# A change to a kernel

A Trainium2 kernel in Tile. Each change is traced through the code before it is run; then its result is given, and at the end why.

## The inputs

From the reference program:

~~~python
D_MODEL = 1024
BATCH = 1
SEQ = 1024
DEPTH = 2
GRID_W = 64
CTX_LEN = 256
Q_BLOCK = 128
ROPE_THETA = 10000.0
EPS = 1e-6
N_MOD = 6
MLA_HEADS = 8
MLA_NOPE = 64
MLA_ROPE = 32
MLA_V = 64
MLA_Q_RANK = 384
MLA_KV_RANK = 256
POOL_WINDOWS = (2, 4, 8, 16)
POOL_WIDTH = 512
POOL_GROUP = POOL_WIDTH // len(POOL_WINDOWS)
MIX0_IN = MLA_Q_RANK + MLA_KV_RANK + MLA_ROPE + POOL_WIDTH
MIX0_OUT = MLA_HEADS * MLA_V + POOL_WIDTH
GQA_HEADS = 8
GQA_KV_HEADS = 2
GQA_HEAD_DIM = 128
GQA_GROUP = GQA_HEADS // GQA_KV_HEADS
GQA_Q_W = GQA_HEADS * GQA_HEAD_DIM
GQA_KV_W = GQA_KV_HEADS * GQA_HEAD_DIM
D_FF = 2816
CONV_W = 3
N_EVEN = (DEPTH + 1) // 2
N_ODD = DEPTH // 2
kernel_name = 'hybrid_mla_pool_gqa_convffn_dit'
_drawn_inputs = setup_inputs
def setup_inputs(seed: int = 0) -> dict:
    key = jax.random.key(seed)
    ks = iter(jax.random.split(key, 32))
    D = D_MODEL
    def normal(shape, scale=1.0):
        return jax.random.normal(next(ks), shape, jnp.float32) * scale
    def gain(shape):
        return 1.0 + 0.05 * normal(shape)
    return {
        'x': normal((BATCH, SEQ, D)),
        'c': normal((BATCH, D)),
        'ctx': normal((BATCH, CTX_LEN, D)),
        'c_ctx': normal((D,)),
        'w_mod': normal((DEPTH, D, N_MOD * D), D ** -0.5),
        'b_mod': normal((DEPTH, N_MOD * D), 0.02),
        'mix0_w_in': normal((N_EVEN, D, MIX0_IN), D ** -0.5),
        'mla_g_q': gain((N_EVEN, MLA_Q_RANK)),
        'mla_w_uq': normal((N_EVEN, MLA_Q_RANK, MLA_HEADS * (MLA_NOPE + MLA_ROPE)), MLA_Q_RANK ** -0.5),
        'mla_g_kv': gain((N_EVEN, MLA_KV_RANK)),
        'mla_w_uk': normal((N_EVEN, MLA_KV_RANK, MLA_HEADS * MLA_NOPE), MLA_KV_RANK ** -0.5),
        'mla_w_uv': normal((N_EVEN, MLA_KV_RANK, MLA_HEADS * MLA_V), MLA_KV_RANK ** -0.5),
        'pool_w': normal((N_EVEN, len(POOL_WINDOWS), POOL_GROUP, POOL_GROUP), POOL_GROUP ** -0.5),
        'pool_scale': gain((N_EVEN, POOL_WIDTH)),
        'mix0_w_out': normal((N_EVEN, MIX0_OUT, D), MIX0_OUT ** -0.5),
        'gqa_w_in': normal((N_ODD, D, GQA_Q_W + 2 * GQA_KV_W), D ** -0.5),
        'gqa_g_q': gain((N_ODD, GQA_HEAD_DIM)),
        'gqa_g_k': gain((N_ODD, GQA_HEAD_DIM)),
        'gqa_w_out': normal((N_ODD, GQA_Q_W, D), GQA_Q_W ** -0.5),
        'ffn_w_up': normal((DEPTH, D, 2 * D_FF), D ** -0.5),
        'ffn_conv_w': normal((DEPTH, CONV_W, D_FF), CONV_W ** -0.5),
        'ffn_conv_b': normal((DEPTH, D_FF), 0.02),
        'ffn_w_down': normal((DEPTH, D_FF, D), D_FF ** -0.5),
        'g_final': gain((D,)),
    }
def setup_inputs(seed=0):
    import zlib
    import numpy as np
    out = dict(_drawn_inputs(seed))
    spreads = {}
    factors = {'ctx': 3.414,
     'mla_g_q': 8.0,
     'mla_g_kv': 5.288,
     'gqa_g_q': 8.0,
     'gqa_g_k': 8.0,
     'ffn_conv_b': 5.111}
    for name, (base, spread) in spreads.items():
        noise = np.random.default_rng([zlib.crc32(name.encode()), seed]).standard_normal(out[name].shape)
        drawn = base * np.exp(spread * noise) if base else spread * noise
        out[name] = __import__('jax').numpy.asarray(drawn.astype(out[name].dtype))
    for name, factor in factors.items():
        out[name] = (out[name] * factor).astype(out[name].dtype)
    return out
~~~

## The kernel

This version passes the check below. Parts that the changes do not touch are left out, as marked.

~~~python
import numpy as np
import concourse.bass as bass
import concourse.tile as tile
from concourse import mybir
F32 = mybir.dt.float32
F32R = mybir.dt.float32r
BF16 = mybir.dt.bfloat16
AF = mybir.ActivationFunctionType
ALU = mybir.AluOpType
AX = mybir.AxisListType
PSUM = bass.MemoryType.PSUM
D = 1024
NLAT = 1024
NCTX = 256
T = NLAT + NCTX
GRID_W = 64
EPS = 1e-6
# ... lines 18 to 23 stand in the diff
def f32(ap):
    return ap.bitcast(F32)
def backbone(tc, a):
    nc = tc.nc
    V, S, P, PE, dma = nc.vector, nc.scalar, nc.gpsimd, nc.tensor, nc.sync
    live = []
    def pool(name, bufs, side, space=None):
        kw = {} if space is None else {"space": space}
        if space is None:
            kw["side"] = side
        cm = tc.tile_pool(name=name, bufs=bufs, reuse_waits="tile", **kw)
        p = cm.__enter__()
        live.append(cm)
        def close():
            live.remove(cm)
            cm.__exit__(None, None, None)
        return p, close
    def mm3(out, pairs, first=True, last=True):
        n = 3 * len(pairs)
        i = 0
        for (wh, wl), (xh, xl) in pairs:
            for w, x in ((wh, xh), (wh, xl), (wl, xh)):
                PE.matmul(out, w, x, start=first and i == 0, stop=last and i == n - 1)
                i += 1
    cpool, _ = pool("const", 1, "left")
    ident = cpool.tile([128, 128], F32, name="ident")
# ... lines 50 to 61 stand in the diff
    V.memset(epst, EPS)
    wpool, _ = pool("w", 1, "left")
    def wsplit(src, n=1024, p=None, tag="w"):
        p = p or wpool
        raw = wpool.tile([128, 1024], F32, name="raw", tag="raw", bufs=2)
        dma.dma_start(raw[:, :n], src)
        hi = p.tile([128, 1024], F32R, name="whi", tag=tag + "h", bufs=2)
        lo = p.tile([128, 1024], F32R, name="wlo", tag=tag + "l", bufs=2)
        P.tensor_scalar(out=hi[:, :n], in0=raw[:, :n], scalar1=1.0, scalar2=0.0, op0=ALU.mult, op1=ALU.add)
        V.tensor_sub(lo[:, :n], raw[:, :n], f32(hi[:, :n]))
        return hi, lo
    def wk(w, k, m0=0, m1=128):
        return tuple(x[:, k * 128 + m0 : k * 128 + m1] for x in w)
    class Tmp:
        def __init__(self, p, **bufs):
            self.p, self.bufs = p, bufs
        def __call__(self, tag, n, dt=F32):
            t = self.p.tile([128, 512], dt, name=tag, tag=tag, bufs=self.bufs[tag])
            return t[:, :n]
        def pair(self, n):
            return self("hi", n, F32R), self("lo", n, F32R)
    def newton(v, ss, n, width, tmp, dst):
        S.activation(v, ss, AF.Identity, scale=1.0 / width, bias=epst[:, 0:1])
        ln = tmp("y", n)
        S.activation(ln, v, AF.Ln)
        S.activation(dst, ln, AF.Exp, scale=-0.5)
        V.tensor_mul(ln, dst, dst)
        V.scalar_tensor_tensor(out=v, in0=ln, scalar=-0.5, in1=v, op0=ALU.mult, op1=ALU.mult)
        V.scalar_tensor_tensor(out=dst, in0=v, scalar=1.5, in1=dst, op0=ALU.add, op1=ALU.mult)
# ... lines 91 to 111 stand in the diff
        PE.matmul(bank, ones, hi, start=True, stop=False)
        PE.matmul(bank, ones, lo, start=False, stop=True)
        newton(acc, bank, n, width, tmp, dst)
    def norm_mod(xs, n, m, first, tmp, psb, dsts):
        r = tmp("r", n)
        rms(xs, n, D, tmp, psb, r)
        for k, (x, (hi, lo)) in enumerate(zip(xs, dsts)):
# ... lines 119 to 149 stand in the diff
    hp, close_hp = pool("h0", 1, "left")
    def alloc_h(p, c, bufs):
        n = CH[c][1]
        if n == 512:
            return [tuple(p.tile([128, 512], F32R, name="h", tag="h", bufs=bufs) for _ in "hl") for _ in range(8)]
        res = []
        for _ in range(4):
            t = [p.tile([128, 2, 256], F32R, name="h", tag="h", bufs=bufs) for _ in "hl"]
            res += [tuple(x[:, j, :] for x in t) for j in (0, 1)]
        return res
    ps, close_ps = pool("psa", 1, None, PSUM)
# ... lines 161 to 167 stand in the diff
        xin[c] = []
        if c == 2:
            for k2 in range(4):
                t = xp.tile([128, 2, 256], F32, name="xin", tag="xin", bufs=4)
                dma.dma_start(t, a["xc"][:, 2 * k2 : 2 * k2 + 2, :])
                xin[c] += [t[:, 0, :], t[:, 1, :]]
        else:
            for k in range(8):
                if k % 2 == 0:
                    t2 = row(k // 2 % 2, name="xin")
                t = t2[:, k % 2 * 512 : k % 2 * 512 + 512]
                dma.dma_start(t, a["xl"][k, :, c0 : c0 + n])
# ... lines 180 to 199 stand in the diff
    d_kr = tc.dram_tile([2, 32, T], F32, name="d_kr")
    d_po = tc.dram_tile([4, 2, 128, T], F32, name="d_po")
    win = {}
    order = [4, 5, 6, 7, 8, 9, 3, 2, 1, 0]
    def getw(i):
# ... lines 205 to 213 stand in the diff
            c0, n = CH[c]
            xs = [raw[i][c] for i in m]
            r = tmp("r", n)
            rms(xs, n, width, tmp, psb, r)
            for i, x in enumerate(xs):
                V.scalar_tensor_tensor(out=x, in0=x, scalar=cols[:, gcol + i : gcol + i + 1], in1=r, op0=ALU.mult, op1=ALU.mult)
                hi, lo = (t[:, c0 : c0 + n] for t in parts[i])
                S.copy(hi, x)
                V.tensor_sub(lo, x, f32(hi))
    def rope_eo(e, o, c, dst, rows, keep):
        c0, n = CH[c]
        if c < 2:
            cs, sn = rt[:rows, 0, c0 : c0 + n], rt[:rows, 1, c0 : c0 + n]
            res = []
            for x, y, op in ((e, o, ALU.subtract), (o, e, ALU.add)):
# ... lines 229 to 231 left out
                P.tensor_tensor(out=r, in0=r, in1=r2, op=op)
                res.append(r)
        else:
            res = [e, o]
        for i, r in enumerate(res):
            hi, lo = (t[:rows] for t in tmp.pair(n))
            S.copy(hi, r)
# ... lines 239 to 244 stand in the diff
            prow = row(0, name="prow")
            P.memset(prow[:, 0:PADL], 0.0)
            P.memset(prow[:, PADL + NLAT : PADC], 0.0)
            P.memset(prow[:, PADC + NCTX : PADW], 0.0)
        if mt in range(4, 9):
            rr = row(mt % 2, name="lr")
            raw[mt] = {c: rr[:, CH[c][0] : CH[c][0] + CH[c][1]] for c in CH}
        for c in (0, 2, 1):
            c0, n = CH[c]
# ... lines 254 to 257 left out
            if mt < 4:
                o = PADL + c0 if c < 2 else PADC
                S.copy(prow[:, o : o + n], b)
            elif mt < 9:
                S.copy(raw[mt][c], b)
            else:
                rope_eo(b[0:32], b[32:64], c, lambda i, z: d_kr[z, 16 * i : 16 * i + 16, c0 : c0 + n], 32, 16)
        if mt == 5:
# ... lines 266 to 274 stand in the diff
            while step < wd:
                h0, h1 = (1, 0) if step == 1 else (step // 2, step // 2)
                nxt = row(1, name="psum")
                if step == 1:
                    P.tensor_add(nxt[:, 1:PADW], prow[:, 0 : PADW - 1], prow[:, 1:PADW])
                    lo_, hi_ = 1, PADW
                else:
                    P.tensor_add(nxt[:, lo_ + h0 : hi_ - h0], cur[:, lo_ : hi_ - 2 * h0], cur[:, lo_ + 2 * h0 : hi_])
                    lo_, hi_ = lo_ + h0, hi_ - h0
                cur, step = nxt, step * 2
            for s0, n in ((PADL, NLAT), (PADC, NCTX)):
                V.tensor_mul(cur[:, s0 : s0 + 8], cur[:, s0 : s0 + 8], edge[:, mt, 0:8])
                V.tensor_mul(cur[:, s0 + n - 8 : s0 + n], cur[:, s0 + n - 8 : s0 + n], edge[:, mt, 8:16])
                V.scalar_tensor_tensor(
# ... lines 289 to 310 stand in the diff
        c0, n = CH[c]
        xs = [tuple(t[:, c0 : c0 + n] for t in cq[k]) for k in range(3)]
        e, o = psb()[:, :n], psb()[:, :n]
# ... lines 314 to 321 stand in the diff
    kb, qb = [kq[0], kq[2]], [kq[1], kq[3]]
    wv = wsplit(a["wuv"])
    for t in range(10):
        t0 = t * 128
        b = psb()
        mm3(b, [((ckv[k][0][:, t0 : t0 + 128], ckv[k][1][:, t0 : t0 + 128]), tuple(x[:, k * 512 : k * 512 + 512] for x in wv)) for k in range(2)])
        b4 = b.rearrange("p (h d) -> p h d", d=64)
        for par in (0, 1):
            hi = vt[t][:, par::2, par * 64 : par * 64 + 64]
            lo = vt[t][:, par::2, 64 - par * 64 : 128 - par * 64]
            S.copy(hi, b4[:, par::2, :])
            V.tensor_sub(lo, b4[:, par::2, :], f32(hi))
    for i in (0, 1):
        for j in (0, 1):
            dma.dma_start(f32(kb[i][j][64:96, :]), d_kr[j])
    close_ps()
# ... lines 338 to 423 stand in the diff
            mm3(st[:, pc : pc + n], [(wk(w, k), tuple(t[:, c0 : c0 + n] for t in cq[k])) for k in range(3)])
        for c, pc in ((2, 1280), (0, 1536), (1, 2048)):
            c0, n = CH[c]
# ... lines 427 to 443 stand in the diff
                return (vt[t][:, h, :],)
            def done(q0, i=i, j=j):
                def f(out):
                    t = ap.tile([128, 256], F32, name="vlo", tag="vlo", bufs=1)
                    d0, s0 = i * 64, 64 - i * 64
                    S.copy(t[d0 : d0 + 64, :], out[s0 : s0 + 64, :])
                    V.tensor_add(al[j][d0 : d0 + 64, q0 : q0 + 256], out[d0 : d0 + 64, :], t[d0 : d0 + 64, :])
                return f
# ... lines 452 to 466 stand in the diff
    HB = 40
    def xs_of(c):
        c0, n = CH[c]
        return [xc[:, k, :] if c == 2 else xl[k][:, c0 : c0 + n] for k in range(8)]
    for k in range(8):
        dma.dma_start(xl[k], a["xl"][k])
    dma.dma_start(xc, a["xc"])
    ps, close_ps = pool("psd", 1, None, PSUM)
    def psb(name="b"):
        return ps.tile([128, 512], F32, name=name, tag="b", bufs=8)
    def project(ws, groups, ops, l):
        jobs = [(g, mt) for g in range(len(groups)) for mt in range(8)]
        got = {}
# ... lines 480 to 483 left out
        for i, (g, mt) in enumerate(jobs):
# ... lines 485 to 494 left out
    A = {}
    for c in (0, 2, 1):
        c0, n = CH[c]
        A[c] = alloc_h(hp, c, HB)
        for k in range(8):
            hi, lo = A[c][k]
            if k < 4:
                src = al[k][:, c0 : c0 + n]
                S.copy(hi, src)
                V.tensor_sub(lo, src, f32(hi))
            else:
                dma.dma_start(f32(hi), d_po[k - 4, 0, :, c0 : c0 + n])
# ... lines 507 to 514 stand in the diff
            for c in ((0, 2), (1,))[g]:
                H[c] = alloc_h(hp, c, HB)
                norm_mod(xs_of(c), CH[c][1], mod[0, 1 if c == 2 else 0], 3, tmp, psb, H[c])
# ... lines 518 to 524 stand in the diff
        def up(f, s):
            if f < NF and (f, s) not in W:
# ... lines 527 to 533 stand in the diff
        mods = list(mods)
        for f in range(NF):
            acts[f] = [row(f % 2, F32R, nm) for nm in ("ah", "al")]
            g = fp.tile([128, 1284], F32, name="g", tag="g", bufs=2)
            for z in (0, 1025) + ((1026, 1283) if 2 in chunks else ()):
                P.memset(g[:, z : z + 1], 0.0)
# ... lines 540 to 550 left out
            def mix(c):
                c0, n = CH[c]
# ... lines 553 to 562 left out
                S.copy(hi, s)
                V.tensor_sub(lo, s, f32(hi))
            if 2 in chunks:
                gate(0); up(f + 1, 0); gate(2); upper(0); upper(2); mix(2)
                down(f)
                gate(1); up(f + 1, 1); upper(1); mix(0); mix(1)
            else:
# ... lines 570 to 580 stand in the diff
                        mm3(b, [(wk(W[e, 2], d), tuple(x[:, c0 : c0 + n] for x in acts[e])) for e in (f - 1, f)])
# ... lines 582 to 593 stand in the diff
    close_xcp()
# ... lines 595 to 600 stand in the diff
    tmp = Tmp(tp, x=1, y=2, z=1, hi=2, lo=2, r=1)
    rc = tp.tile([128, NLAT], F32, name="rc")
    rs = tp.tile([128, NLAT], F32, name="rs")
    dma.dma_start(rc, a["rc"])
    dma.dma_start(rs, a["rs"])
    k1 = [[row(g, F32R, f"k1{g}{h}") for h in "hl"] for g in (0, 1)]
    qtiles = {}
    def q_of(h, c):
        if h < 4:
            return qx[h][:, CH[c][0] : CH[c][0] + CH[c][1]]
        if (h, c) not in qtiles:
            qtiles[h, c] = hp.tile([128, 512], F32, name="q", tag="h", bufs=HB)
        return qtiles[h, c]
    def rope1(b, c, gcol, dst, n):
        c0 = CH[c][0]
        t = tmp("y", n)
        V.scalar_tensor_tensor(out=t, in0=b, scalar=cols[:, gcol : gcol + 1], in1=rc[:, c0 : c0 + n], op0=ALU.mult, op1=ALU.mult)
        for d0 in (0, 64):
            s0 = 64 - d0
            V.scalar_tensor_tensor(
                out=dst[d0 : d0 + 64], in0=b[s0 : s0 + 64], scalar=cols[s0 : s0 + 64, gcol : gcol + 1],
                in1=rs[s0 : s0 + 64, c0 : c0 + n], op0=ALU.mult, op1=ALU.mult,
# ... lines 623 to 629 stand in the diff
    def kpart(g, c):
        c0, n = CH[c]
        b = psb("k")[:, :n]
        mm3(b, [(wk(win[8 + g], k), H[c][k]) for k in range(8)])
        r, t = tmp("r", n), tmp("z", n)
        if c < 2:
            rms([b], n, 128, tmp, psb, r)
            rope1(b, c, G1K, t, n)
            V.tensor_mul(t, t, r)
        else:
            rms([b], n, 128, tmp, psb, r)
            V.scalar_tensor_tensor(out=t, in0=b, scalar=cols[:, G1K : G1K + 1], in1=r, op0=ALU.mult, op1=ALU.mult)
# ... lines 642 to 678 stand in the diff
        b = psb("rt")
# ... lines 680 to 710 stand in the diff
    close_vp()
    ps, close_ps = pool("pse", 1, None, PSUM)
# ... lines 713 to 727 stand in the diff
            H[g] = alloc_h(hp, g, HB)
            norm_mod(xs_of(g), 512, mod[1, 0], 3, tmp, psb, H[g])
    close_n()
    ffn(1, H, (0, 1), ())
    tmp, close_n = norm_pool("n3")
    for c in (0, 1):
        c0, n = CH[c]
        r = tmp("r", n)
        xs = xs_of(c)
# ... lines 737 to 747 left out
def _rope(dim):
    rows = NLAT // GRID_W
# ... lines 750 to 755 left out
def layout(i):
# ... lines 757 to 790 left out
    edge = np.ones((4, 16), np.float32)
# ... lines 792 to 818 left out
~~~

## The check

Each version is built for the chip and then run in the instruction-level simulator with its race detector on. The run must end, and the outputs must be finite and agree with the reference within bounds. A version can fail by a data race, a semaphore race, a deadlock, NaN or inf, wrong values, a read of memory that it has not written, or a refusal by the build. The simulator fills memory that was never written with NaN and refuses most reads of bytes that still belong to an earlier tile. Tile gives a tile its slot at its first write; tiles of one tag take their slots in the order in which the code first writes them, while other ready work may be reordered; a deadlock over slots is found when the kernel is built.

## Change 1, to the kernel above

~~~diff
--- before.py
+++ after.py
@@ -18,6 +18,7 @@
 DFF = 2816
 NF = DFF // 128
 WINDOWS = (2, 4, 8, 16)
+LAG = 4
 CH = {0: (0, 512), 1: (512, 512), 2: (1024, 256)}
 PADL, PADC, PADW = 8, 8 + 1024 + 8, 1024 + 256 + 24
 GQ, GKV, PSC, G1Q, G1K, GFIN, NCOL = 0, 3, 5, 9, 10, 11, 19
@@ -50,12 +51,10 @@
     cols = cpool.tile([128, NCOL], F32, name="cols")
     bmod = cpool.tile([128, 2, 48], F32, name="bmod")
     convw = cpool.tile([128, 2, 4, NF], F32, name="convw")
-    edge = cpool.tile([128, 4, 16], F32, name="edge")
     ones = cpool.tile([128, 128], F32R, name="ones")
     sel = cpool.tile([128, 240], F32R, name="sel")
     epst = cpool.tile([128, 1], F32, name="epst")
     mod = {(l, w): cpool.tile([128, 48], F32, name=f"mod{l}{w}") for l in (0, 1) for w in (0, 1)}
-    rq = cpool.tile([128, 8, 8], F32, name="rq")
     V.memset(f32(ones), 1.0)
     V.memset(f32(sel), 0.0)
     V.memset(f32(sel[:, 112:128]), 1.0)
@@ -91,21 +90,13 @@
     def rms(xs, n, width, tmp, psb, dst):
         bank = psb("ss")[:, :n]
         acc = tmp("x", n)
-        acc2 = tmp("z", n) if len(xs) > 4 else None
         for j, x in enumerate(xs):
             if j == 0:
                 S.activation(acc, x, AF.Square)
-            elif j == 1 and acc2 is not None:
-                S.activation(acc2, x, AF.Square)
             else:
                 sq = tmp("y", n)
                 S.activation(sq, x, AF.Square)
-                if acc2 is not None and j in (3, 5):
-                    P.tensor_add(acc2, acc2, sq)
-                else:
-                    V.tensor_add(acc, acc, sq)
-        if acc2 is not None:
-            V.tensor_add(acc, acc, acc2)
+                (V if j >= len(xs) - 2 else P).tensor_add(acc, acc, sq)
         hi, lo = tmp.pair(n)
         S.copy(hi, acc)
         V.tensor_sub(lo, acc, f32(hi))
@@ -119,31 +110,51 @@
             sh = m[:, first * 8 + k : first * 8 + k + 1]
             sc = m[:, first * 8 + 8 + k : first * 8 + 9 + k]
             t = tmp("y", n)
-            V.scalar_tensor_tensor(out=t, in0=x, scalar=sc, in1=r, op0=ALU.mult, op1=ALU.mult)
-            S.activation(hi, t, AF.Identity, bias=sh)
-            V.scalar_tensor_tensor(out=lo, in0=t, scalar=sh, in1=f32(hi), op0=ALU.add, op1=ALU.subtract)
+            if k % 2 == 0:
+                V.scalar_tensor_tensor(out=t, in0=x, scalar=sc, in1=r, op0=ALU.mult, op1=ALU.mult)
+                S.activation(hi, t, AF.Identity, bias=sh)
+                V.scalar_tensor_tensor(out=lo, in0=t, scalar=sh, in1=f32(hi), op0=ALU.add, op1=ALU.subtract)
+            else:
+                P.tensor_mul(t, x, r)
+                P.tensor_scalar(out=t, in0=t, scalar1=sc, scalar2=sh, op0=ALU.mult, op1=ALU.add)
+                S.copy(hi, t)
+                V.tensor_sub(lo, t, f32(hi))
     rowp, _ = pool("row", 1, "left")
     def row(which, dt=F32, name="row"):
         return rowp.tile([128, PADW], dt, name=name, tag=f"row{which}", bufs=2)
-    modp, close_modp = pool("modp", 1, "right")
-    silc = [modp.tile([128, D], F32, name=f"silc{w}") for w in (0, 1)]
-    wmp, close_wmp = pool("wm", 1, "right")
-    for w in (0, 1):
-        dma.dma_start(silc[w], a["cvec"][w].partition_broadcast(128))
-        S.activation(silc[w], silc[w], AF.Silu)
     dma.dma_start(bmod, a["bmod"])
-    def mod_cols(p, l, n, k, whos):
-        wm = p.tile([128, D], F32, name="wm", tag="wm", bufs=2)
-        junk = p.tile([128, D], BF16, name="junk", tag="junk", bufs=1)
+    def tables(name):
+        tc.keep_in_program_order(S.preload_act_table_set(name))
+    def open_mod(name):
+        p, close = pool(name, 1, "right")
+        tables("silu_and_others")
+        sil = []
+        for w in (0, 1):
+            t = p.tile([128, D], F32, name=f"silc{w}")
+            dma.dma_start(t, a["cvec"][w].partition_broadcast(128))
+            S.activation(t, t, AF.Silu)
+            sil.append(t)
+        return p, sil, close
+    def mod_cols(l, n, k, whos):
         i = n * 8 + k
+        if i % 3 == 2:
+            wm = modp.tile([128, D], F32, name="wm", tag="wm", bufs=1)
+        else:
+            wm = wpool.tile([128, D], F32, name="wm", tag="raw", bufs=2)
         dma.dma_start(wm, a["wmod"][l, i])
         for j, w in enumerate(whos):
+            if j == len(whos) - 1:
+                out = wm
+            else:
+                out = modp.tile([128, D], BF16, name="junk", tag="junk", bufs=1)
             V.tensor_tensor_reduce(
-                out=wm if j == len(whos) - 1 else junk, in0=wm, in1=silc[w], op0=ALU.mult, op1=ALU.add,
+                out=out, in0=wm, in1=silc[w], op0=ALU.mult, op1=ALU.add,
                 scale=1.0, scalar=bmod[:, l, i : i + 1], accum_out=mod[l, w][:, i : i + 1],
             )
             if n in (1, 4):
                 P.tensor_scalar(out=mod[l, w][:, i : i + 1], in0=mod[l, w][:, i : i + 1], scalar1=1.0, scalar2=1.0, op0=ALU.mult, op1=ALU.add)
+    modp, silc, close_modp = open_mod("mod0")
+    tables("natural_log_exp_and_others")
     cqp, close_cqp = pool("cqp", 1, "left")
     cq = [[cqp.tile([128, T], F32R, name=f"cq{i}{h}") for h in "hl"] for i in range(3)]
     ckv = [[cqp.tile([128, T], F32R, name=f"ckv{i}{h}") for h in "hl"] for i in range(2)]
@@ -161,7 +172,7 @@
     def psb(name="b"):
         return ps.tile([128, 512], F32, name=name, tag="b", bufs=8)
     xp, close_xp = pool("xin", 1, "right")
-    tmp = Tmp(xp, x=1, z=1, y=3, hi=1, lo=1, r=1)
+    tmp = Tmp(xp, x=2, y=4, hi=1, lo=1, r=1)
     xin = {}
     for c in (0, 2, 1):
         c0, n = CH[c]
@@ -180,20 +191,25 @@
                 xin[c].append(t)
         if c == 0:
             for k in range(8):
-                mod_cols(wmp, 0, 0, k, (0, 1))
-                mod_cols(wmp, 0, 1, k, (0, 1))
+                mod_cols(0, 0, k, (0,))
+                mod_cols(0, 1, k, (0,))
                 if k == 0:
                     dma.dma_start(cols, a["cols"])
                     dma.dma_start(ident, a["ident"])
                     dma.dma_start(convw, a["convw"])
-                    dma.dma_start(edge, a["edge"])
     H = {}
     for c in (0, 2, 1):
         H[c] = alloc_h(hp, c, 40)
+        if c == 2:
+            for k in range(8):
+                mod_cols(0, 0, k, (1,))
+                mod_cols(0, 1, k, (1,))
         norm_mod(xin[c], CH[c][1], mod[0, 1 if c == 2 else 0], 0, tmp, psb, H[c])
     close_xp()
     tp, close_tp = pool("ta", 1, "right")
     tmp = Tmp(tp, x=2, y=2, hi=2, lo=2, r=1)
+    edge = tp.tile([128, 4, 16], F32, name="edge")
+    dma.dma_start(edge, a["edge"])
     rt = tp.tile([128, 2, NLAT], F32, name="rt")
     dma.dma_start(rt, a["rt"])
     d_qr = tc.dram_tile([4, 128, T], F32, name="d_qr")
@@ -205,9 +221,15 @@
         if i < len(order) and order[i] not in win:
             win[order[i]] = wsplit(a["win0"][order[i]])
     getw(0)
-    mods = [(0, n, k) for n in (3, 4, 2, 5) for k in range(8)]
+    mods = [(0, n, k) for n in (2, 3) for k in range(8)]
     raw = {}
-    pw = None
+    ph = tp.tile([128, 512], F32R, name="ph")
+    pl = tp.tile([128, 512], F32R, name="pl")
+    praw = wpool.tile([128, 1024], F32, name="raw", tag="raw", bufs=2)
+    dma.dma_start(praw[:, :512], a["pw"])
+    P.tensor_scalar(out=ph, in0=praw[:, :512], scalar1=1.0, scalar2=0.0, op0=ALU.mult, op1=ALU.add)
+    V.tensor_sub(pl, praw[:, :512], f32(ph))
+    pools = []
     d_parts = {}
     def lowrank(m, parts, width, gcol):
         for c in (0, 2, 1):
@@ -239,6 +261,21 @@
             V.tensor_sub(lo, r, f32(hi))
             dma.dma_start(dst(i, 0), f32(hi[:keep]))
             dma.dma_start(dst(i, 1), f32(lo[:keep]))
+    def pool_out(g, d):
+        for c in (0, 2, 1):
+            c0, n = CH[c]
+            o = PADL + c0 if c < 2 else PADC
+            b = psb()[:, :n]
+            hi, lo = tmp.pair(n)
+            S.copy(hi, d[:, o : o + n])
+            V.tensor_sub(lo, d[:, o : o + n], f32(hi))
+            mm3(b, [(wk((ph, pl), g), (hi, lo))])
+            hi, lo = tmp.pair(n)
+            sc = cols[:, PSC + g : PSC + g + 1]
+            S.activation(hi, b, AF.Identity, scale=sc)
+            V.scalar_tensor_tensor(out=lo, in0=b, scalar=sc, in1=f32(hi), op0=ALU.mult, op1=ALU.subtract)
+            dma.dma_start(d_po[g, 0, :, c0 : c0 + n], f32(hi))
+            dma.dma_start(d_po[g, 1, :, c0 : c0 + n], f32(lo))
     for idx, mt in enumerate(order):
         w = win[mt]
         if mt < 4:
@@ -266,9 +303,9 @@
             lowrank((4, 5), ckv, 256, GKV)
         if mt == 8:
             lowrank((6, 7, 8), cq, 384, GQ)
-        for _ in range(4):
+        for _ in range(2):
             if mods:
-                mod_cols(wmp, *mods.pop(0), (0, 1))
+                mod_cols(*mods.pop(0), (0, 1))
         if mt < 4:
             wd = WINDOWS[mt]
             cur, step = prow, 1
@@ -289,22 +326,9 @@
                     out=cur[:, s0 : s0 + n], in0=cur[:, s0 : s0 + n], scalar=1.0 / wd, in1=prow[:, s0 : s0 + n],
                     op0=ALU.mult, op1=ALU.subtract,
                 )
-            if pw is None:
-                pw = wsplit(a["pw"], 512)
-            for c in (0, 2, 1):
-                c0, n = CH[c]
-                o = PADL + c0 if c < 2 else PADC
-                b = psb()[:, :n]
-                hi, lo = tmp.pair(n)
-                S.copy(hi, cur[:, o : o + n])
-                V.tensor_sub(lo, cur[:, o : o + n], f32(hi))
-                mm3(b, [(wk(pw, mt), (hi, lo))])
-                hi, lo = tmp.pair(n)
-                sc = cols[:, PSC + mt : PSC + mt + 1]
-                S.activation(hi, b, AF.Identity, scale=sc)
-                V.scalar_tensor_tensor(out=lo, in0=b, scalar=sc, in1=f32(hi), op0=ALU.mult, op1=ALU.subtract)
-                dma.dma_start(d_po[mt, 0, :, c0 : c0 + n], f32(hi))
-                dma.dma_start(d_po[mt, 1, :, c0 : c0 + n], f32(lo))
+            pools.append((mt, cur))
+        if len(pools) > 1:
+            pool_out(*pools.pop(0))
     close_hp()
     we, wo = wsplit(a["weo"][0], 384), wsplit(a["weo"][1], 384)
     for c in (0, 2, 1):
@@ -314,8 +338,9 @@
         mm3(e, [(wk(we, k), xs[k]) for k in range(3)])
         mm3(o, [(wk(wo, k), xs[k]) for k in range(3)])
         rope_eo(e, o, c, lambda i, z: d_qr[2 * i + z, :, c0 : c0 + n], 128, 128)
+    pool_out(*pools.pop(0))
     close_tp()
-    close_wmp()
+    close_modp()
     ap, close_ap = pool("att0", 1, "right")
     vt = [ap.tile([128, 8, 128], F32R, name=f"v{t}") for t in range(10)]
     kq = [[ap.tile([128, T], F32R, name=f"{x}{i}{h}") for h in "hl"] for i in (0, 1) for x in "kq"]
@@ -338,86 +363,97 @@
     al = [row(j % 2, name=f"al{j}") for j in range(4)]
     psS, close_psS = pool("psS", 1, None, PSUM)
     class Attn:
-        def __init__(self, p, psp, half):
-            self.p, self.ps, self.half, self.pend = p, psp, half, None
-        def scores(self, qh, ql, kh, kl, q0, spans, sc):
+        def __init__(self, p, psp, half, lag):
+            self.p, self.ps, self.half, self.lag = p, psp, half, lag
+            self.slot, self.units, self.late = 0, [], None
+        def stage(self, qh, ql, kh, kl, q0, steps, sc, *weigh):
             st = self.ps.tile([128, 2560], F32, name="S", tag="S", bufs=1)
-            late = []
-            rows = []
-            for i, (base, pieces) in enumerate(spans):
-                tot = sum(w for _, _, w in pieces)
-                rows.append((i, base, tot))
-                for j, (pc, kc, w) in enumerate(pieces):
+            mx = [self.p.tile([128, 4], F32, name="mx", tag="mx", bufs=6) for _ in (0, 1)]
+            got = [0, 0]
+            probs = []
+            for pieces, maxima in steps:
+                for i, pc, kc, w in pieces:
                     qs = slice(q0 + i * 128, q0 + i * 128 + 128)
                     o = st[:, pc : pc + w]
                     PE.matmul(o, qh[:, qs], kh[:, kc : kc + w], start=True, stop=False)
                     PE.matmul(o, qh[:, qs], kl[:, kc : kc + w], start=False, stop=False)
                     PE.matmul(o, ql[:, qs], kh[:, kc : kc + w], start=False, stop=True)
-                    yield
-                    if i == 1 and j == 0:
-                        self.soft(st, rows[0], sc)
-                if i == 1:
-                    self.soft(st, rows[1], sc)
-        def soft(self, st, r, sc):
-            i, base, tot = r
-            s = st[:, base : base + tot]
-            mx = self.p.tile([128, 1], F32, name="mx", tag="mx", bufs=8)
-            V.reduce_max(mx, s, axis=AX.X)
-            scale, neg = sc(i)
-            V.tensor_scalar(out=mx, in0=mx, scalar1=neg, scalar2=-1.0 if neg is scale else 1.0, op0=ALU.mult, op1=ALU.mult)
-            pr = self.p.tile([128, T], F32, name="p", tag="p", bufs=4)
-            sm = self.p.tile([128, 1], F32, name="sm", tag="sm", bufs=8)
-            S.activation(pr[:, :tot], s, AF.Exp, scale=scale, bias=mx[:, 0:1], accum_out=sm[:, 0:1])
+                for i, pc, w, row in maxima:
+                    V.reduce_max(mx[i][:, got[i] : got[i] + 1], st[:, pc : pc + w], axis=AX.X)
+                    got[i] += 1
+                    if row:
+                        probs.append(self.soft(st[:, row[0] : row[1]], mx[i], got[i], *sc(i)))
+                self.slot += 1
+                if self.units and self.units[0][0] <= self.slot:
+                    self.unit()
+            self.weigh(probs, *weigh)
+        def soft(self, s, mx, pieces, scale, neg):
+            nb = mx[:, 2:3]
+            if pieces == 2:
+                V.tensor_scalar(out=nb, in0=mx[:, 0:1], scalar1=mx[:, 1:2], scalar2=neg, op0=ALU.max, op1=ALU.mult)
+            else:
+                V.tensor_scalar(out=nb, in0=mx[:, 0:1], scalar1=neg, scalar2=1.0, op0=ALU.mult, op1=ALU.mult)
+            n = s.shape[-1]
+            pr = self.p.tile([128, T], F32, name="p", tag="p", bufs=5)[:, :n]
+            sm = self.p.tile([128, 1], F32, name="sm", tag="sm", bufs=6)
+            S.activation(pr, s, AF.Exp, scale=scale, bias=nb, accum_out=sm[:, 0:1])
             V.reciprocal(sm, sm)
-            P.tensor_scalar(out=pr[:, :tot], in0=pr[:, :tot], scalar1=sm[:, 0:1], scalar2=1.0, op0=ALU.mult, op1=ALU.mult)
-            self.cur.append(pr)
+            P.tensor_scalar(out=pr, in0=pr, scalar1=sm[:, 0:1], scalar2=1.0, op0=ALU.mult, op1=ALU.mult)
+            return pr
         def weigh(self, probs, kts, pos, pv, done):
-            out = self.ps.tile([128, 256], F32, name="pv", tag="pv", bufs=1)
+            out = []
             n = len(kts)
-            todo = []
             for u in range(0, n, 2):
-                tb = self.ps.tile([128, 512], F32, name="T", tag="T", bufs=2)
-                for j in (0, 1):
-                    for i in (0, 1):
-                        c = pos(i, kts[u + j])
-                        PE.transpose(tb[:, (2 * j + i) * 128 : (2 * j + i) * 128 + 128], probs[i][:, c : c + 128], ident)
-                hi = self.half("th")
-                lo = self.half("tl")
-                S.copy(hi, tb)
-                V.tensor_sub(lo, tb, f32(hi))
-                todo.append((u, hi, lo))
-                yield
-                if len(todo) > 1:
-                    self.pvmm(out, pv, kts, *todo.pop(0), n)
-            while todo:
-                self.pvmm(out, pv, kts, *todo.pop(0), n)
-                yield
-            done(out)
-        def pvmm(self, out, pv, kts, u, hi, lo, n):
-            for j in (0, 1):
-                t = kts[u + j]
-                ms = pv(t)
-                h, l = hi[:, j * 256 : j * 256 + 256], lo[:, j * 256 : j * 256 + 256]
-                ops = [(ms[0], h), (ms[0], l)] + ([(ms[1], h)] if len(ms) > 1 else [])
-                for x, (st, mv) in enumerate(ops):
-                    PE.matmul(out, st, mv, start=(u + j == 0 and x == 0), stop=(u + j == n - 1 and x == len(ops) - 1))
-        def stage(self, sc_args, w_args):
-            self.cur = []
-            ga = self.scores(*sc_args) if sc_args else iter(())
-            gb = self.weigh(*self.pend) if self.pend else iter(())
-            la = lb = True
-            while la or lb:
-                la = la and next(ga, 0) is None
-                lb = lb and next(gb, 0) is None
-            self.pend = (self.cur,) + w_args if sc_args else None
-    LAT = ((0, ((0, 0, 512), (512, 512, 512), (1024, 1024, 256))), (1280, ((1280, 1024, 256), (1536, 0, 512), (2048, 512, 512))))
-    CTX = ((0, ((0, 1024, 256),)), (512, ((512, 1024, 256),)))
+                def first(u=u):
+                    if u == 0:
+                        out.append(self.ps.tile([128, 256], F32, name="pv", tag="pv", bufs=1))
+                    tb = self.ps.tile([128, 512], F32, name="T", tag="T", bufs=2)
+                    for j in (0, 1):
+                        for i in (0, 1):
+                            c = pos(i, kts[u + j])
+                            PE.transpose(tb[:, (2 * j + i) * 128 : (2 * j + i) * 128 + 128], probs[i][:, c : c + 128], ident)
+                    hi, lo = self.half("th"), self.half("tl")
+                    S.copy(hi, tb)
+                    V.tensor_sub(lo, tb, f32(hi))
+                    def second():
+                        for j in (0, 1):
+                            ms = pv(kts[u + j])
+                            h, l = hi[:, j * 256 : j * 256 + 256], lo[:, j * 256 : j * 256 + 256]
+                            ops = [(ms[0], h), (ms[0], l)] + ([(ms[1], h)] if len(ms) > 1 else [])
+                            for x, (st, mv) in enumerate(ops):
+                                PE.matmul(out[0], st, mv, start=(u + j == 0 and x == 0), stop=(u + j == n - 1 and x == len(ops) - 1))
+                        if u + 2 == n:
+                            done(out[0])
+                    return second
+                self.units.append((self.slot + self.lag, first))
+        def unit(self):
+            late = self.units.pop(0)[1]()
+            if self.late:
+                self.late()
+            self.late = late
+        def flush(self):
+            while self.units:
+                self.unit()
+            if self.late:
+                self.late()
+            self.late = None
+    LAT = (
+        ([(0, 0, 0, 512)], []),
+        ([(0, 512, 512, 512)], [(0, 0, 1024, None)]),
+        ([(0, 1024, 1024, 256), (1, 1280, 1024, 256)], [(0, 1024, 256, (0, 1280))]),
+        ([(1, 1536, 0, 512)], [(1, 1280, 768, None)]),
+        ([(1, 2048, 512, 512)], [(1, 2048, 512, (1280, 2560))]),
+    )
+    CTX = (([(0, 0, 1024, 256), (1, 512, 1024, 256)], [(0, 0, 256, (0, 256)), (1, 512, 256, (512, 768))]),)
     def lat_pos(i, t):
         return t * 128 if i == 0 else (256 + t * 128 if t < 8 else (t - 8) * 128)
-    at = Attn(ap, psS, lambda name: ap.tile([128, 512], F32R, name=name, tag=name, bufs=2))
+    at = Attn(ap, psS, lambda name: ap.tile([128, 512], F32R, name=name, tag=name, bufs=2), LAG)
     SC0 = 96 ** -0.5
+    wqk = {0: wsplit(a["wqk"][0], 640)}
+    in_order = tc.manual_schedule(engines={mybir.EngineType.PE})
+    in_order.__enter__()
     for j in range(4):
-        w = wsplit(a["wqk"][j], 640)
+        w = wqk.pop(j)
         st = psS.tile([128, 2560], F32, name="S", tag="S", bufs=1)
         for c, pc in ((0, 0), (1, 512), (2, 1024)):
             c0, n = CH[c]
@@ -427,17 +463,24 @@
             mm3(st[:, pc : pc + n], [(wk(w, 3 + k), tuple(t[:, c0 : c0 + n] for t in ckv[k])) for k in range(2)])
         for i in (0, 1):
             src = st[i * 64 : i * 64 + 64]
+            h = 2 * j + i
+            for z in (0, 1):
+                dma.dma_start(f32(qb[i][z][64:80, :]), d_qr[z, h * 16 : h * 16 + 16, :])
+                dma.dma_start(f32(qb[i][z][80:96, :]), d_qr[2 + z, h * 16 : h * 16 + 16, :])
             hi, lo = qb[i]
             S.copy(hi[0:64, :], src[:, 0:1280])
             V.tensor_sub(lo[0:64, :], src[:, 0:1280], f32(hi[0:64, :]))
+            if at.units:
+                at.unit()
             hi, lo = kb[i]
             for d0, s0, n in ((1024, 1280, 256), (0, 1536, 1024)):
                 S.copy(hi[0:64, d0 : d0 + n], src[:, s0 : s0 + n])
                 V.tensor_sub(lo[0:64, d0 : d0 + n], src[:, s0 : s0 + n], f32(hi[0:64, d0 : d0 + n]))
-            h = 2 * j + i
-            for z in (0, 1):
-                dma.dma_start(f32(qb[i][z][64:80, :]), d_qr[z, h * 16 : h * 16 + 16, :])
-                dma.dma_start(f32(qb[i][z][80:96, :]), d_qr[2 + z, h * 16 : h * 16 + 16, :])
+            if at.units:
+                at.unit()
+        at.flush()
+        if j < 3:
+            wqk[j + 1] = wsplit(a["wqk"][j + 1], 640)
         for i in (0, 1):
             h = 2 * j + i
             def pv(t, h=h):
@@ -452,15 +495,18 @@
             ops = tuple(x[0:96, :] for x in qb[i] + kb[i])
             for q0 in (1024, 0, 256, 512, 768):
                 if q0 == 1024:
-                    at.stage(ops + (q0, CTX, lambda i: (SC0, SC0)), ((8, 9), lambda i, t: (t - 8) * 128, pv, done(q0)))
+                    at.stage(*ops, q0, CTX, lambda i: (SC0, -SC0), (8, 9), lambda i, t: (t - 8) * 128, pv, done(q0))
                 else:
-                    at.stage(ops + (q0, LAT, lambda i: (SC0, SC0)), (tuple(range(10)), lat_pos, pv, done(q0)))
-    at.stage(None, None)
+                    at.stage(*ops, q0, LAT, lambda i: (SC0, -SC0), tuple(range(10)), lat_pos, pv, done(q0))
+    at.flush()
+    in_order.__exit__(None, None, None)
     close_psS()
     close_ap()
     close_cqp()
     xlp, _ = pool("x", 1, "left")
     xl = [xlp.tile([128, NLAT], F32, name=f"x{k}") for k in range(8)]
+    modp, silc, close_modp = open_mod("mod1")
+    tables("natural_log_exp_and_others")
     xcp, close_xcp = pool("xc", 1, "right")
     xc = xcp.tile([128, 8, NCTX], F32, name="xc")
     hp, close_hp = pool("h", 1, "left")
@@ -507,8 +553,10 @@
                 dma.dma_start(f32(lo), d_po[k - 4, 1, :, c0 : c0 + n])
     def norm_pool(name):
         np_, close = pool(name, 1, "right")
-        return Tmp(np_, x=2, z=2, y=4, hi=2, lo=2, r=2), close
+        return Tmp(np_, x=2, y=2, hi=1, lo=1, r=1), close
     tmp, close_n = norm_pool("n0")
+    for k in range(8):
+        mod_cols(0, 4, k, (0, 1))
     H = {}
     for g, mt in project(a["wout0"], ((0, 2), (1,)), A, 0):
         if mt == 7:
@@ -518,7 +566,7 @@
     close_n()
     def ffn(l, H, chunks, mods):
         fp, close_fp = pool(f"ffn{l}", 1, "right")
-        order = [c for c in (0, 2, 1) if c in chunks]
+        dp, close_dp = pool(f"dn{l}", 1, "right")
         width = 1284 if 2 in chunks else 1026
         G0 = {0: 1, 1: 513, 2: 1027}
         W = {}
@@ -527,7 +575,7 @@
                 W[f, s] = wsplit(a["wup"][l, 2 * f + s])
         def down(f):
             if (f, 2) not in W:
-                W[f, 2] = wsplit(a["wdn"][l, f], p=fp, tag="dn")
+                W[f, 2] = wsplit(a["wdn"][l, f], p=dp, tag="dn")
         up(0, 0)
         up(0, 1)
         acts = {}
@@ -570,11 +618,11 @@
                 gate(0); up(f + 1, 0); gate(1); upper(0); mix(0)
                 down(f)
                 up(f + 1, 1); upper(1); mix(1)
-            for _ in range(3):
+            for _ in range(4):
                 if mods:
-                    mod_cols(fp, *mods.pop(0))
+                    mod_cols(*mods.pop(0))
             if f % 2 == 1:
-                for c in order:
+                for c in chunks:
                     c0, n = CH[c]
                     for d in range(8):
                         b = psb("d")[:, :n]
@@ -582,12 +630,14 @@
                         x = xs_of(c)[d]
                         m = mod[l, 1 if c == 2 else 0]
                         V.scalar_tensor_tensor(out=x, in0=b, scalar=m[:, 40 + d : 41 + d], in1=x, op0=ALU.mult, op1=ALU.add)
+        close_dp()
         close_fp()
-    mods1 = [(1, n, k, (0, 1) if n < 2 else (0,)) for n in (0, 1, 2, 3, 4, 5) for k in range(8)]
+        tables("natural_log_exp_and_others")
+    mods1 = [(0, 5, k, (0, 1)) for k in range(8)] + [(1, n, k, (0, 1) if n < 2 else (0,)) for n in range(6) for k in range(8)]
     ffn(0, H, (0, 1, 2), mods1)
     tmp, close_n = norm_pool("n1")
     H = {}
-    for c in (0, 2, 1):
+    for c in (0, 1, 2):
         H[c] = alloc_h(hp, c, HB)
         norm_mod(xs_of(c), CH[c][1], mod[1, 1 if c == 2 else 0], 0, tmp, psb, H[c])
     close_n()
@@ -595,6 +645,7 @@
     close_modp()
     vp, close_vp = pool("v1", 1, "right")
     v1 = [[vp.tile([128, 256], F32R, name=f"v1{t}{h}") for h in "hl"] for t in range(10)]
+    rq, nrq = (vp.tile([128, 8, 8], F32, name=n) for n in ("rq", "nrq"))
     qlp, close_qlp = pool("q1", 1, "right")
     qx = [qlp.tile([128, NLAT], F32, name=f"q1{h}") for h in range(4)]
     tp, close_tp = pool("tb", 1, "right")
@@ -623,7 +674,7 @@
             )
         P.tensor_add(dst, dst, t)
     win = {}
-    order = [8, 9] + list(range(8))
+    order = [0, 1, 8, 9, 2, 3, 4, 5, 6, 7]
     def getw(i):
         if i < len(order) and order[i] not in win:
             win[order[i]] = wsplit(a["win1"][order[i]])
@@ -642,37 +693,45 @@
         hi, lo = (x[:, c0 : c0 + n] for x in k1[g])
         S.copy(hi, t)
         V.tensor_sub(lo, t, f32(hi))
+    ssq = {c: psb("ssq") for c in (0, 1)}
+    def qpart(h, c):
+        b = psb("q")
+        mm3(b, [(wk(win[h], k), H[c][k]) for k in range(8)])
+        sq, (hi, lo) = tmp("y", 512), tmp.pair(512)
+        S.activation(sq, b, AF.Square)
+        P.tensor_scalar(out=hi, in0=sq, scalar1=1.0, scalar2=0.0, op0=ALU.mult, op1=ALU.add)
+        V.tensor_sub(lo, sq, f32(hi))
+        st = sel[:, 112 - 16 * h : 240 - 16 * h]
+        PE.matmul(ssq[c], st, hi, start=h == 0, stop=False)
+        PE.matmul(ssq[c], st, lo, start=False, stop=h == 7)
+        rope1(b, c, G1Q, q_of(h, c), 512)
     getw(0)
     getw(1)
-    for c in (0, 2, 1):
-        for g in (0, 1):
-            kpart(g, c)
-    wv = [wsplit(a["wv1"][i]) for i in (0, 1)]
-    for t in (0, 1, 2, 3, 8, 9, 4, 5, 6, 7):
-        c = 2 if t > 7 else t // 4
+    qpart(0, 0)
+    qpart(1, 0)
+    qpart(0, 1)
+    getw(2)
+    qpart(1, 1)
+    getw(3)
+    for c in (0, 1, 2):
+        kpart(0, c)
+    wv = [wsplit(a["wv1"][0])]
+    for c in (0, 1, 2):
+        kpart(1, c)
+    wv.append(wsplit(a["wv1"][1]))
+    for t in range(10):
+        c = t // 4
         t0 = t * 128 - CH[c][0]
         b = psb("v")[:, :256]
         mm3(b, [(tuple(x[:, t0 : t0 + 128] for x in H[c][k]), tuple(x[:, (k % 4) * 256 : (k % 4) * 256 + 256] for x in wv[k // 4])) for k in range(8)])
         hi, lo = v1[t]
         S.copy(hi, b)
         V.tensor_sub(lo, b, f32(hi))
-    ssq = {c: psb("ssq") for c in (0, 1)}
-    getw(2)
-    for h in range(8):
-        for c in (0, 1):
-            n = 512
-            b = psb("q")
-            mm3(b, [(wk(win[h], k), H[c][k]) for k in range(8)])
-            if c == 0:
-                getw(h + 3)
-            sq, (hi, lo) = tmp("y", n), tmp.pair(n)
-            S.activation(sq, b, AF.Square)
-            P.tensor_scalar(out=hi, in0=sq, scalar1=1.0, scalar2=0.0, op0=ALU.mult, op1=ALU.add)
-            V.tensor_sub(lo, sq, f32(hi))
-            st = sel[:, 112 - 16 * h : 240 - 16 * h]
-            PE.matmul(ssq[c], st, hi, start=h == 0, stop=False)
-            PE.matmul(ssq[c], st, lo, start=False, stop=h == 7)
-            rope1(b, c, G1Q, q_of(h, c), n)
+    getw(4)
+    for h in range(2, 8):
+        qpart(h, 0)
+        getw(h + 3)
+        qpart(h, 1)
     for c in (0, 1):
         r = tmp("r", 512)
         newton(tmp("x", 512), ssq[c], 512, 128, tmp, r)
@@ -680,31 +739,43 @@
         for i in range(4):
             PE.transpose(b[:, i * 128 : i * 128 + 128], r[:, i * 128 : i * 128 + 128], ident)
         S.activation(rq[:, 4 * c : 4 * c + 4, :], b.rearrange("p (i h z) -> p i h z", i=4, z=16)[:, :, :, 0], AF.Copy, scale=128 ** -0.5)
+        P.tensor_scalar(out=nrq[:, 4 * c : 4 * c + 4, :], in0=rq[:, 4 * c : 4 * c + 4, :], scalar1=-1.0, scalar2=1.0, op0=ALU.mult, op1=ALU.mult)
     close_ps()
     close_tp()
     ap, close_ap = pool("att1", 1, "right")
     psS, close_psS = pool("psS1", 1, None, PSUM)
     def half(name):
         return hp.tile([128, 512], F32R, name=name, tag="h", bufs=HB)
-    at = Attn(ap, psS, half)
-    ot = {(h, c): hp.tile([128, 512], F32, name="o", tag="h", bufs=HB) for h in range(8) for c in (0, 1)}
-    for h in range(8):
-        g = h // 4
+    at = Attn(ap, psS, half, LAG)
+    A = {c: [None] * 8 for c in (0, 1)}
+    def qsplit(h):
         qp = [wpool.tile([128, NLAT], F32R, name=f"q{z}", tag=f"w{z}", bufs=2) for z in "hl"]
         for c in (0, 1):
             hi, lo = (x[:, 512 * c : 512 * c + 512] for x in qp)
             P.tensor_scalar(out=hi, in0=q_of(h, c), scalar1=1.0, scalar2=0.0, op0=ALU.mult, op1=ALU.add)
             V.tensor_sub(lo, q_of(h, c), f32(hi))
-            for q0 in (512 * c, 512 * c + 256):
-                def done(out, h=h, q0=q0):
-                    S.copy(ot[h, q0 // 512][:, q0 % 512 : q0 % 512 + 256], out)
-                def pv(t, g=g):
-                    return tuple(x[:, g * 128 : g * 128 + 128] for x in v1[t])
-                def sc(i, h=h, q0=q0):
-                    s = rq[:, q0 // 128 + i, h : h + 1]
-                    return s, s
-                at.stage((hi, lo, k1[g][0], k1[g][1], q0 % 512, LAT, sc), (tuple(range(10)), lat_pos, pv, done))
-    at.stage(None, None)
+        return qp
+    qs = {0: qsplit(0)}
+    in_order = tc.manual_schedule(engines={mybir.EngineType.PE})
+    in_order.__enter__()
+    for h in range(8):
+        g = h // 4
+        for q0 in (0, 256, 512, 768):
+            if q0 == 512 and h < 7:
+                qs[h + 1] = qsplit(h + 1)
+            def done(out, h=h, c=q0 // 512, o=q0 % 512):
+                if A[c][h] is None:
+                    A[c][h] = (half("oh"), half("ol"))
+                hi, lo = (x[:, o : o + 256] for x in A[c][h])
+                S.copy(hi, out)
+                V.tensor_sub(lo, out, f32(hi))
+            def pv(t, g=g):
+                return tuple(x[:, g * 128 : g * 128 + 128] for x in v1[t])
+            def sc(i, h=h, t=q0 // 128):
+                return rq[:, t + i, h : h + 1], nrq[:, t + i, h : h + 1]
+            at.stage(*qs[h], *k1[g], q0, LAT, sc, tuple(range(10)), lat_pos, pv, done)
+    at.flush()
+    in_order.__exit__(None, None, None)
     close_psS()
     close_ap()
     close_qlp()
@@ -713,15 +784,6 @@
     def psb(name="b"):
         return ps.tile([128, 512], F32, name=name, tag="b", bufs=8)
     tmp, close_n = norm_pool("n2")
-    A = {}
-    for c in (0, 1):
-        A[c] = []
-        for h in range(8):
-            hi = hp.tile([128, 512], F32R, name="oh", tag="h", bufs=HB)
-            lo = hp.tile([128, 512], F32R, name="ol", tag="h", bufs=HB)
-            S.copy(hi, ot[h, c])
-            V.tensor_sub(lo, ot[h, c], f32(hi))
-            A[c].append((hi, lo))
     H = {}
     for g, mt in project(a["wout1"], ((0,), (1,)), A, 1):
         if mt == 7:
~~~

### Trace

1. Hunks, in order.
 - `LAG = 4` is new. `edge` and `rq` leave `cpool`; `edge` goes to pool "ta", `rq`/`nrq` to `vp`.
 - `rms` drops `acc2` and tag z, and adds on GpSimd except for the last two.
 - `norm_mod` sends odd k through GpSimd.
 - `open_mod`/`mod_cols` use `silc`, `wm` and `junk`, plus the "raw" slots of `wpool`. Activation tables are preloaded.
 - Layer 0: the mod columns are split by `whos`. `ph`/`pl` replace `pw`, and `pool_out` runs one trip late through `pools`.
 - `Attn` is rewritten: a queue of units with `self.slot` and `lag`; tags S (1), pv (1), T (2), p (5), mx (6), sm (6); PE under `manual_schedule`.
 - The layer 0 loop prefetches `wqk` and runs units between the copies.
 - Later: mod1, smaller norm pools, pool `dn`, H allocated in order 0, 1, 2, `qpart`, `nrq`, `qsplit`, and A written directly by `done`.

2. `rms` and `norm_mod`. With 8 inputs, j = 1..5 add on P and j = 6, 7 on V, all on the SBUF tiles `acc` and `sq`. With `[b]` from PSUM only the Square activation reads the bank. Odd k does `P.tensor_mul(t, x, r)`, where x is SBUF. GpSimd therefore gets no PSUM operand. The value x·r·sc+sh matches the even path.

3. Mod columns. Who writes each column before its read? n = 0, 1 for w=0 come at c == 0, and for w=1 under `if c == 2:` before that `norm_mod`. `mods` holds 16 entries and ten trips pop 2 each, so n = 2, 3 complete. n = 4 is written right after `norm_pool("n0")`. n = 5 is first in `mods1`: four at f=0 and four at f=1, ahead of the `f % 2 == 1` block that reads `m[:, 40 + d ...]`. All 56 entries fit in NF=22 trips of 4. Every column has its writer.

4. `pool_out`. mt = 3, 2, 1, 0 append (mt, cur). After mt=2 item 3 is popped, after mt=1 item 2, after mt=0 item 1, and item 0 after the rope loop. Does a later row tile need the slot of an unread `cur`? For mt=2 the "psum" tiles use tag row1, bufs 2, while `cur` of mt=3 holds one slot. wd=8 has three trips: nxt1 takes the free slot, and nxt2 needs another while `cur` of mt=3 and nxt1 are both live. That depends on which WINDOWS entry applies: mt=3 has wd=16 (4 trips), mt=2 has wd=8. nxt2 is written from nxt1, so both row1 slots are needed beside the pending one. The order test is made in step 5.

5. Tag row1 at mt=2: `row(1, name="psum")` appears to be the only tag in the loop. A third live tile would need the release of mt=3's `cur`, which is read in `pool_out(3, …)` after mt=2's chain in program order. Those reads (S.copy, V.tensor_sub) depend only on mt=3 data and the free tmp slots, and no manual order binds S, V or P here, so a ready instruction may be scheduled ahead. The chain closes only through reordering, since the copies are independent of nxt2. This leaves a risk, not a certainty.

6. Score layout. LAT row 0 fills columns 0–1280 and row 1 fills 1280–2560. Maxima are 0–1024 and 1024–1280, then 1280–2048 and 2048–2560, so each column is covered once. Bank 2 takes both 256-wide groups in sequence, each complete before the next `start=True`; the Trainium skill's PSUM page says a start clears bits, not data. Signs: `neg` is -SC0 or `nrq`, and `nb` = max·neg. S takes 5 banks, T 2, pv 1: eight in all.

7. Closures. `first(u=u)` owns its `hi, lo`; `out` is per `weigh`; `done` runs at u+2 == n. The next pv tile is first written in `second` of its u=0, after the old `done` was issued. th/tl need two slots: `second(u)` precedes `first(u+2)`. These are sound.

8. Do five "p" slots suffice when PE is held in program order? Run j=0, i=0 from slot 0; LAT has 5 steps and 5 units, CTX has 1 and 1.
 - CTX: slot 1; its unit is due at 5.
 - LAT1: slots 2–6; the CTX unit runs at 5; its own units are due at 10.
 - LAT2: slots 7–11; L1u0, u1 run at 10, 11; its units are due at 15.
 - LAT3: slots 12–16; L1u2..u4 run at 12–14, L2u0, u1 at 15, 16; due at 20. Its first probability tile is made in the step of slot 14, when L1's two, L2's two and this one make 5. It fits.
 - LAT4: slots 17–21; L2u2..u4 run at 17–19, L3u0, u1 at 20, 21; due at 25. Again at most 5.

9. There is no flush between i=0 and i=1: `at.flush()` sits only before the `for i` loop and after the j loop. The next stage is CTX of i=1. Its single step makes both `soft` calls before `self.slot` becomes 22. Live tiles: L3 two (u2, u3, u4 still to come), L4 two, CTX two, so 6 against `bufs=5`. The second CTX tile C1 needs L3's first tile. That tile is read by `probs[i][:, c : c + 128]` in every unit, u4 included.

10. Where is L3u4 in the PE stream? Slot 22: CTX scores, then L3u2. Slot 23: first LAT scores of i=1, then L3u3. Slot 24: second LAT scores (columns 512–1023), then L3u4. The LAT scores write a new S tile with `bufs=1`, which needs the CTX S tile released, hence the Exp that reads st[512:768] into C1. The cycle:
 - LAT scores wait for S, held until Exp(C1) has read it;
 - Exp(C1) waits for a p slot, held until the L3u4 transposes;
 - the L3u4 transposes stand behind the LAT scores on PE.
 Could bank-wise release help? Slot 23 writes bank 0 only, but slot 24 writes bank 1, where C1's scores lie, and still precedes L3u4. The cycle stays.

11. Could the scheduler lift L3u4 ahead? `tc.manual_schedule(engines={mybir.EngineType.PE})` wraps the whole loop; by its name and `in_order` it fixes PE to code order, so no. The old version had no such block.

12. Remaining places. Layer 1 has no CTX stage, so its pattern stays at 5. H takes 16+16+8 = 40 slots; q of heads 4–7 take 8, freed by H[2] after v tiles 8 and 9. A reaches 32 tiles while q tiles drain in `qsplit`. `rq`/`nrq` live in `vp`, closed after attention. Nothing there comes earlier.

13. Weighing: step 10 is a closed cycle over tags p and S and the PE order, certain at the first i=0 to i=1 passage and independent of timing. Step 5 is only possible, and would be the same kind. A slot deadlock is found when the kernel is built, so it should precede any numeric result. The forecast is deadlock.

Verdict before the run: it deadlocks (chance of passing: 7 in 100).

### Result

The version deadlocked.

~~~text
DeadlockException: Deadlock detected!
Tile wm_6353 (needed by I-6354, InstDMACopy from kernel.py::144) is waiting for a slot of tag 'raw' of pool 'w' (bufs=2); all of that tag's slots are held by raw_4275, wm_6346.
Tile whi_4277 (needed by I-4279, InstTensorScalarPtr from kernel.py::69) is waiting for a slot of tag 'wh' of pool 'w' (bufs=2); all of that tag's slots are held by whi_2277, whi_3277.
Tile S_2666 (needed by I-2669, InstMatmult from kernel.py::378) is waiting for a slot of tag 'S' (without tag= or offset=, a tile's tag is its name) of pool 'psS' (bufs=1); all of that tag's slots are held by S_2630.
Tile p_2648 (needed by I-2650, InstActivation from kernel.py::399) is waiting for a slot of tag 'p' (without tag= or offset=, a tile's tag is its name) of pool 'att0' (bufs=5); all of that tag's slots are held by p_2462, p_2506, p_2568, p_2612, p_2641.
If the tiles on a line above must be live at the same time, raise bufs= for their tag or give some of them another tag.
  line 877, in kernel: nc = build(arrays)
  line 871, in build: with tile.TileContext(nc) as tc:
~~~

## Trying a fix

Steps 9 and 10 found this fault. `p_2648` is the second CTX tile of i=1; `p_2462`, `p_2506`, `p_2568`, `p_2612` and `p_2641` are the five before it. `S_2666` is the next LAT stage's S, waiting for CTX's `S_2630`. The 'wh' and 'raw' lines fit later work queued behind.

~~~diff
--- before.py
+++ after.py
@@ -395,5 +395,5 @@
                 V.tensor_scalar(out=nb, in0=mx[:, 0:1], scalar1=neg, scalar2=1.0, op0=ALU.mult, op1=ALU.mult)
             n = s.shape[-1]
-            pr = self.p.tile([128, T], F32, name="p", tag="p", bufs=5)[:, :n]
+            pr = self.p.tile([128, T], F32, name="p", tag="p", bufs=self.nprob)[:, :n]
             sm = self.p.tile([128, 1], F32, name="sm", tag="sm", bufs=6)
             S.activation(pr, s, AF.Exp, scale=scale, bias=nb, accum_out=sm[:, 0:1])
@@ -449,4 +449,5 @@
         return t * 128 if i == 0 else (256 + t * 128 if t < 8 else (t - 8) * 128)
     at = Attn(ap, psS, lambda name: ap.tile([128, 512], F32R, name=name, tag=name, bufs=2), LAG)
+    at.nprob = 6
     SC0 = 96 ** -0.5
     wqk = {0: wsplit(a["wqk"][0], 640)}
@@ -748,4 +749,5 @@
         return hp.tile([128, 512], F32R, name=name, tag="h", bufs=HB)
     at = Attn(ap, psS, half, LAG)
+    at.nprob = 5
     A = {c: [None] * 8 for c in (0, 1)}
     def qsplit(h):
~~~

Recounting i=1 gives L3, L4 and CTX six tiles at slot 22; L3 leaves at 24, and L4, CTX and the next LAT again make six at slot 27, never seven. Layer 1 stays at five. The sixth slot costs 5120 bytes per partition in att0, where the printed pools sum to about 222,800 bytes, below the roughly 227,500 of att1. Space and a second fault hidden behind this one are the remaining risks; a pass is likelier than not. Chance of passing: 77 in 100.

The patched version passed the check.

The run confirms that six p slots in layer 0 and five in layer 1 let the build finish; the patched version was not run on a chip. The patch cures the fault and adds no order. It keeps `LAG = 4` and gives up 5120 bytes per partition in `att0`, since CTX tiles of 256 columns still take 1280-wide slots. The pool sums were not tested separately. The printed code shows no other place to mend.

## Why change 1 failed

The rule is that a slot returns only after the last use of its tile, here a PE read, and under a fixed PE order that read must not stand behind work that needs the slot. It comes from the message and the code's `bufs`. Before the change one stage was pending in `self.pend`, so two stages held at most four probability tiles in `bufs=4`, and no `manual_schedule` bound PE.

On a chip. The build stops while the instructions are being ordered, so no program exists and nothing reaches a chip.

The trace in hindsight. The forecast was right. Steps 8 to 11 decided it: six probability tiles against five slots, with the cycle over p, S and the PE order. The message lists the p and S waits and their holders; the PE order comes from the code.

Step 7 is false where it says "`second(u)` precedes `first(u+2)`". In `unit`, the next unit's `first` runs before `self.late()`, so `first(u+2)` comes first and `second(u)` precedes only `first(u+4)`. Two th/tl slots still suffice.

Step 11 took the meaning of `manual_schedule` from its name; the message agrees with that reading. Step 5's row1 doubt stands in code that the patched version keeps, and that version builds, so the doubt does not stop the build. Step 12's layer 1 slot counts are likewise unchanged there.

To carry over. When work is delayed by a lag queue under a fixed engine order, count the live tiles of each tag in the steady run and at every change of stage kind. Include a short stage that allocates all its tiles in one step, and ask which later instruction frees each slot.
